# A change to a kernel

A Trainium2 kernel in Tile. Each change is traced through the code before it is run; then its result is given, and at the end why.

## The inputs

From the reference program:

~~~python
D_MODEL = 1024
BATCH = 1
SEQ = 2048
DEPTH = 1
EXPAND = 2
D_MIX = EXPAND * D_MODEL
D_FOURIER = D_MIX // 2
D_GLA = D_MIX - D_FOURIER
N_FOURIER_GROUPS = 4
FOURIER_GROUP = D_FOURIER // N_FOURIER_GROUPS
N_GLA_HEADS = 4
D_GLA_KEY = D_GLA // 2
GLA_HEAD_K = D_GLA_KEY // N_GLA_HEADS
GLA_HEAD_V = D_GLA // N_GLA_HEADS
GATE_RANK = 16
GATE_LOGIT_NORMALIZER = 16.0
CHUNK = 64
EPS = 1e-6
SPLIT_SIZES = (D_FOURIER, D_FOURIER, D_GLA_KEY, D_GLA_KEY, D_GLA, D_GLA, GATE_RANK, GATE_RANK)
D_IN_PROJ = D_FOURIER * 2 + D_GLA_KEY * 2 + D_GLA * 2 + GATE_RANK * 2
kernel_name = "hymba_fnet_bigla_adaln_encoder"
_drawn_inputs = setup_inputs
def setup_inputs(seed: int = 0) -> dict:
    key = jax.random.key(seed)
    ks = jax.random.split(key, 16)
    f32 = jnp.float32
    nrm = lambda k, shape, s: jax.random.normal(k, shape, f32) * s
    return {
        "x": nrm(ks[0], (BATCH, SEQ, D_MODEL), 1.0),
        "c": nrm(ks[1], (BATCH, D_MODEL), 1.0),
        "norm_g": 1.0 + nrm(ks[2], (DEPTH, D_MODEL), 0.02),
        "w_ada": nrm(ks[3], (DEPTH, D_MODEL, 3 * D_MODEL), D_MODEL ** -0.5),
        "b_ada": nrm(ks[4], (DEPTH, 3 * D_MODEL), 0.02),
        "w_in": nrm(ks[5], (DEPTH, D_MODEL, D_IN_PROJ), D_MODEL ** -0.5),
        "w_fmap": nrm(ks[6], (DEPTH, N_FOURIER_GROUPS, FOURIER_GROUP, FOURIER_GROUP), FOURIER_GROUP ** -0.5),
        "w_af": nrm(ks[7], (DEPTH, GATE_RANK, D_GLA_KEY), GATE_RANK ** -0.5),
        "b_af": nrm(ks[8], (DEPTH, D_GLA_KEY), 0.1),
        "w_ab": nrm(ks[9], (DEPTH, GATE_RANK, D_GLA_KEY), GATE_RANK ** -0.5),
        "b_ab": nrm(ks[10], (DEPTH, D_GLA_KEY), 0.1),
        "gla_norm_g": 1.0 + nrm(ks[11], (DEPTH, D_GLA), 0.02),
        "w_out": nrm(ks[12], (DEPTH, D_MIX, D_MODEL), D_MIX ** -0.5),
        "final_g": 1.0 + nrm(ks[13], (D_MODEL,), 0.02),
    }
def setup_inputs(seed=0):
    import zlib
    import numpy as np
    out = dict(_drawn_inputs(seed))
    spreads = {}
    factors = {'norm_g': 3.886, 'b_af': 4.513, 'b_ab': 3.995, 'gla_norm_g': 8.0, 'final_g': 2.733}
    for name, (base, spread) in spreads.items():
        noise = np.random.default_rng([zlib.crc32(name.encode()), seed]).standard_normal(out[name].shape)
        drawn = base * np.exp(spread * noise) if base else spread * noise
        out[name] = __import__('jax').numpy.asarray(drawn.astype(out[name].dtype))
    for name, factor in factors.items():
        out[name] = (out[name] * factor).astype(out[name].dtype)
    return out
~~~

## The kernel

This version passes the check below. Parts that the changes do not touch are left out, as marked.

~~~python
import math
from contextlib import ExitStack
import numpy as np
import concourse.bass as bass
import concourse.bacc as bacc
import concourse.tile as tile
from concourse import mybir
from concourse._compat import with_exitstack
from concourse.bass_utils import run_bass_kernel_spmd
F32 = mybir.dt.float32
F32R = mybir.dt.float32r
BF16 = mybir.dt.bfloat16
U8 = mybir.dt.uint8
AF = mybir.ActivationFunctionType
ALU = mybir.AluOpType
PSUM = bass.MemoryType.PSUM
DRAM = bass.MemoryType.DRAM
P = 128
L = 2048
D = 1024
KT = D // P
NG = 4
WC = 264
EPS = 1e-6
SLOT = {0: (8, None), 8: (9, None), 4: (10, 11), 2: (13, 15), 6: (12, 14),
        5: (1, 5), 3: (0, 4), 1: (3, 7), 7: (2, 6)}
PAIRS = [(0, 8), (1, 2), (3, 4), (5, 6), (7,)]
@with_exitstack
def hybrid_kernel(ctx, tc, i, out):
    nc = tc.nc
    V, S, G, T = nc.vector, nc.scalar, nc.gpsimd, nc.tensor
    def load(dst, src):
        nc.sync.dma_start(dst, src)
    def store(dst, src):
        nc.sync.dma_start(dst, src)
    def split(hi, lo, src):
        S.activation(hi, src, AF.Copy)
        V.tensor_tensor(lo, src, hi.bitcast(F32), ALU.subtract)
    def mm3(ps, terms):
        n = 3 * len(terms)
        k = 0
        for (ah, al, bh, bl) in terms:
            for a, b in ((ah, bh), (ah, bl), (al, bh)):
                T.matmul(ps, a, b, start=(k == 0), stop=(k == n - 1))
                k += 1
    dram = ctx.enter_context(tc.tile_pool(name="dram", bufs=1, space=DRAM))
    qd_ = dram.tile([P, 8, 4, 256], F32, name="q_d")
    kd_ = dram.tile([P, 8, 4, 256], F32, name="k_d")
    vd_ = dram.tile([16, P, 4 * WC], F32, name="v_d")
    rd_ = dram.tile([P, 16, 8, P], F32, name="r_d")
    yd_ = dram.tile([P, 16, 8, P], F32, name="yf_d")
    gd_ = dram.tile([P, L], F32, name="g_d")
    sd_ = dram.tile([16, 2, P, 256], F32, name="sb_d")
    fd_ = dram.tile([P, NG, 1024], F32, name="fold_d")
    gt_ = dram.tile([P, D], F32, name="gate_d")
    wd_ = dram.tile([16, P, D], F32, name="wo_d")
    od_ = dram.tile([16, 2, P, 512], F32, name="ob_d")
    cp = ctx.enter_context(tc.tile_pool(name="const", bufs=1))
    ident = cp.tile([P, P], F32, name="ident")
    ones = cp.tile([P, P], F32, name="ones")
    gs = cp.tile([P, KT], F32, name="gs")
    shift = cp.tile([P, KT], F32, name="shift")
    cact = cp.tile([P, KT], F32, name="cact")
    mhalf = cp.tile([P, 4], F32, name="mhalf")
    gcol = cp.tile([P, KT], F32, name="gcol")
    V.memset(ones[:], 1.0)
    V.memset(mhalf[:], -0.5)
    big = ctx.enter_context(tc.tile_pool(name="big", bufs=8))
    def big_tile(name):
        return big.tile([P, 4096], F32R, tag="big", name=name)
    def big_f32(name):
        return big.tile([P, 4096], F32, tag="big", name=name)
    ph1 = ExitStack()
    wp = ph1.enter_context(tc.tile_pool(name="w", bufs=3, side="right"))
    sp = ph1.enter_context(tc.tile_pool(name="stage", bufs=2, side="right"))
    pj = ph1.enter_context(tc.tile_pool(name="pj", bufs=3, space=PSUM, side="right"))
    fstack = ExitStack()
    up = fstack.enter_context(tc.tile_pool(name="u", bufs=1))
    pf = fstack.enter_context(tc.tile_pool(name="pf", bufs=1, space=PSUM))
    def pj_tile():
        return pj.tile([P, 512], F32, tag="pj", name="pj")
    def load_w_half(src, cols, h, pool=None):
        if pool is None:
            stg = sp.tile([P, 4, WC], F32, tag="wst", name="wst", bufs=1)
        else:
            stg = pool.tile([P, 4, 256], F32, tag="wst0", name="wst", bufs=2)
        load(stg[:, :, 0:cols], src[:, 4 * h:4 * h + 4, :])
        hi = wp.tile([P, 4, WC], F32R, tag="whi", name="whi")
        lo = wp.tile([P, 4, WC], F32R, tag="wlo", name="wlo")
        split(hi[:, :, 0:cols], lo[:, :, 0:cols], stg[:, :, 0:cols])
        return hi, lo
    def load_w(src, cols):
        return [load_w_half(src, cols, h) for h in range(2)]
    def stage_tile():
        return sp.tile([P, 512], F32, tag="st", name="st")
    def evac_q(blk, dst, scale, c, b, ps):
        s = stage_tile()
        S.activation(s[:], ps, AF.Copy, scale=scale)
        store(dst[:, 2 * b:2 * b + 2, 2 * (blk % 2) + c, :], s[:].rearrange("p (a t) -> p a t", a=2))
    hT = []
    with ExitStack() as st_stack:
        st = st_stack.enter_context(tc.tile_pool(name="start", bufs=2))
        ccol = st.tile([P, KT], F32, name="ccol", bufs=1)
        bcol = st.tile([P, KT, 2], F32, name="bcol", bufs=1)
        ng = st.tile([P, KT], F32, name="ng", bufs=1)
# ... lines 106 to 109 left out
        load(gcol[:], i["gla_g"])
        S.activation(cact[:], ccol[:], AF.Silu)
        def new_h(b):
            hT.append(tuple(big_tile(f"hT_{n}{b}")[:].rearrange("p (k t) -> p k t", k=KT) for n in ("hi", "lo")))
            return hT[b]
        def modulate(hi, lo, x, k, n):
            g_, s_ = gs[:, k:k + 1], shift[:, k:k + 1]
            if n != 512 and k in (1, 3, 5, 7):
                V.tensor_scalar(x, x, g_, s_, ALU.mult, ALU.add)
                V.tensor_copy(hi, x)
                V.tensor_tensor(lo, x, hi.bitcast(F32), ALU.subtract)
                return
            S.activation(hi, x, AF.Identity, bias=s_, scale=g_)
            if n == 512:
                rest = st.tile([P, 512], F32, tag="rest", name="rest")
                S.activation(rest[:], hi.bitcast(F32), AF.Identity, bias=s_, scale=-1.0)
                V.scalar_tensor_tensor(lo, x, g_, rest[:], ALU.mult, ALU.add)
            else:
                V.tensor_scalar(x, x, g_, s_, ALU.mult, ALU.add)
                V.tensor_tensor(lo, x, hi.bitcast(F32), ALU.subtract)
        def load_rows(tt):
            xr = st.tile([P, D], F32, tag="xr", name="xr", bufs=2)
            load(xr[:], i["x"][tt * P:(tt + 1) * P, :])
            return xr
        def rms(xr, pin=False):
            ms = st.tile([P, 2], F32, tag="ms", name="ms", bufs=4)
            sq = S.activation(xr[:], xr[:], AF.Square, accum_out=ms[:, 0:1])
            if pin:
                tc.keep_in_program_order(sq)
            G.tensor_scalar(ms[:, 1:2], ms[:, 0:1], 1.0 / D, EPS, ALU.mult, ALU.add)
            rs = st.tile([P, 1], F32, tag="rs", name="rs", bufs=4)
            G.tensor_tensor(rs[:], ms[:, 1:2], mhalf[:, 0:1], ALU.pow)
            return rs
        def load_x(hb):
            b, o = hb // 2, (hb % 2) * 256
            xb = st.tile([P, KT, 256], F32, tag="xb", name="xb", bufs=2)
            load(xb[:], i["xT"][b][:, :, o:o + 256])
            return xb
        def bcast_rstd(pair):
            rb = pf.tile([P, 256], F32, tag="pq", name="rb", bufs=2)
            for t in range(2):
                T.matmul(rb[:, t * P:(t + 1) * P], pair[t][:, 0:1].to_broadcast([P, P]), ident[:],
                         start=True, stop=True)
            return rb
        xt = up.tile([P, KT, 512], F32, tag="U", name="xt")
        ada = [big_f32(f"ada{j}") for j in range(4)]
        fin = big_f32("fold_in")
        fout = big_f32("fold_out")
        tabs = fin[:, 0:1024].rearrange("p (k w) -> p k w", k=2)
        wf = fin[:, 1024:3072].rearrange("p (g k d) -> p g k d", g=NG, k=2)
        def ada_block(j):
            return ada[j // 2][:, (j % 2) * 2048:(j % 2 + 1) * 2048].rearrange("p (k w) -> p k w", k=KT)
        wst0 = []
        def load_wst(h):
            stg = st.tile([P, 4, 256], F32, tag="wst0", name="wst", bufs=2)
            load(stg[:], i["w_in"][0][:, 4 * h:4 * h + 4, :])
            wst0.append(stg)
        for n in range(2):
            load(xt[:, 4 * n:4 * n + 4], i["xT"][0][:, 4 * n:4 * n + 4])
        load(tabs, i["chtab"].rearrange("k p w -> p k w"))
        load(wf[:, 0:2], i["w_fmap"][0:2].rearrange("g (k p) d -> p g k d", p=P))
        load(wf[:, 2:4], i["w_fmap"][2:4].rearrange("g (k p) d -> p g k d", p=P))
        load(ada_block(0), i["w_ada"][0])
        load_wst(0)
        load(ada_block(1), i["w_ada"][1])
        load(ada_block(2), i["w_ada"][2])
        load(ada_block(3), i["w_ada"][3])
        load_wst(1)
        load(ada_block(4), i["w_ada"][4])
        load(ada_block(5), i["w_ada"][5])
        load(ada_block(6), i["w_ada"][6])
        load(ada_block(7), i["w_ada"][7])
        rows = [load_rows(4), load_rows(5)]
        xb = load_x(2)
        def split_wst(h):
            hi = wp.tile([P, 4, WC], F32R, tag="whi", name="whi")
            lo = wp.tile([P, 4, WC], F32R, tag="wlo", name="wlo")
            S.activation(hi[:, :, 0:256], wst0[h][:], AF.Copy)
            KO(V.tensor_tensor(lo[:, :, 0:256], wst0[h][:], hi[:, :, 0:256].bitcast(F32), ALU.subtract))
            w_u0.append((hi, lo))
        p8 = st_stack.enter_context(tc.tile_pool(name="p8", bufs=1, space=PSUM))
        def fold(g):
            for w in range(2):
                ps = p8.tile([P, 2, 256], F32, tag="fold", name="fold")
                for ct in range(2):
                    for k in range(2):
                        T.matmul(ps[:, ct, :], tabs[:, k, w * 256 + ct * P:w * 256 + (ct + 1) * P], wf[:, g, k, :],
                                 start=(k == 0), stop=(k == 1))
                S.activation(fout[:, (2 * g + w) * 512:(2 * g + w + 1) * 512], ps[:].rearrange("p c d -> p (c d)"),
                             AF.Copy)
        KO = tc.keep_in_program_order
        w_u0 = []
        ssum = st.tile([P, 512], F32, tag="ssum", name="ssum", bufs=1)
        for k in range(KT):
# ... lines 204 to 206 left out
            sq = st.tile([P, 512], F32, tag="rest", name="sq")
            S.activation(sq[:], xt[:, k, :], AF.Square)
            KO(V.tensor_tensor(ssum[:], ssum[:], sq[:], ALU.add))
        b1 = st.tile([P, KT], F32, name="b1", bufs=1)
        KO(V.tensor_scalar(b1[:], bcol[:, :, 1], 1.0, None, ALU.add))
        fold(0)
        ss = pf.tile([P, 4], F32, tag="pq", name="ss", bufs=2)
        for t in range(4):
            T.matmul(ss[:, t:t + 1], ssum[:, t * P:(t + 1) * P], ones[:, 0:1], start=True, stop=True)
        ms0 = st.tile([P, 4], F32, name="ms0", bufs=1)
        rs0 = st.tile([P, 4], F32, name="rs0", bufs=1)
        rb0 = st.tile([P, 512], F32, name="rb0", bufs=1)
        accs = {}
        def accum(j):
            wa = ada_block(j)
            acc = accs[j] = st.tile([P, 256], F32, tag="acc", name="acc")
            if False:
                G.tensor_scalar(acc[:], wa[:, 0], cact[:, 0:1], None, ALU.mult)
                for k in range(1, KT):
                    G.tensor_scalar(wa[:, k], wa[:, k], cact[:, k:k + 1], None, ALU.mult)
                    G.tensor_tensor(acc[:], acc[:], wa[:, k], ALU.add)
                return
            KO(V.tensor_scalar(acc[:], wa[:, 0], cact[:, 0:1], None, ALU.mult))
            for k in range(1, KT):
                KO(V.scalar_tensor_tensor(acc[:], wa[:, k], cact[:, k:k + 1], acc[:], ALU.mult, ALU.add))
        hi0, lo0 = new_h(0)
        u_ps = [pj_tile() for _ in range(3)] + [pf.tile([P, 512], F32, tag="mp", name="quad", bufs=2)]
        V.tensor_scalar(ms0[:], ss[:], 1.0 / D, EPS, ALU.mult, ALU.add)
        G.tensor_tensor(rs0[:], ms0[:], mhalf[:], ALU.pow)
        rbp = pf.tile([P, 512], F32, tag="pq", name="rbp", bufs=2)
        for t in range(4):
            T.matmul(rbp[:, t * P:(t + 1) * P], rs0[:, t:t + 1].to_broadcast([P, P]), ident[:], start=True, stop=True)
        S.activation(rb0[:], rbp[:], AF.Copy)
        accum(0)
        split_wst(0)
        fold(1)
        for j in range(KT):
            wa = ada_block(j)
            cps = pf.tile([P, 2], F32, tag="pq", name="cps", bufs=2)
            for w in range(2):
                if j in (2, 4, 6):
                    for k in range(KT):
                        T.matmul(cps[:, w:w + 1], wa[:, k, w * P:(w + 1) * P], cact[:, k:k + 1],
                                 start=(k == 0), stop=(k == KT - 1))
                else:
# ... lines 252 to 254 left out
            KO(V.scalar_tensor_tensor(gs[:, j:j + 1], cps[:, 1:2], b1[:, j:j + 1], ng[:, j:j + 1], ALU.add, ALU.mult))
            g_, s_ = gs[:, j:j + 1], shift[:, j:j + 1]
            hi, lo = hi0[:, j, :], lo0[:, j, :]
            KO(S.activation(hi, xt[:, j, :], AF.Identity, bias=s_, scale=g_))
            rest = st.tile([P, 512], F32, tag="rest", name="rest")
            KO(S.activation(rest[:], hi.bitcast(F32), AF.Identity, bias=s_, scale=-1.0))
            for n in {0: (1,), 1: (3,), 3: (5,), 5: (7,)}.get(j, ()):
                accum(n)
            KO(V.scalar_tensor_tensor(lo, xt[:, j, :], g_, rest[:], ALU.mult, ALU.add))
            if j == 2:
                split_wst(1)
            if j == 5:
                pair = [rms(x, True) for x in rows]
            wh, wl = (x[:, j % 4, 0:256] for x in w_u0[j // 4])
            for t in range(4):
                ts_ = slice(t * P, (t + 1) * P)
                for n, (a, b) in enumerate(((hi[:, ts_], wh), (hi[:, ts_], wl), (lo[:, ts_], wh))):
                    T.matmul(u_ps[t][:, 0:256], a, b, start=(j == 0 and n == 0), stop=(j == KT - 1 and n == 2))
        for g in range(2, NG):
            fold(g)
        for hb in range(2, 8):
            b, o = hb // 2, (hb % 2) * 256
            if hb % 2 == 0:
                new_h(b)
            if hb == 5:
                store(fd_, fout[:].rearrange("p (g w) -> p g w", g=NG))
            if hb > 2:
                rows, xb = [load_rows(2 * hb), load_rows(2 * hb + 1)], load_x(hb)
                pair = [rms(x) for x in rows]
            rb = bcast_rstd(pair)
            if hb == 2:
                for k in range(KT):
                    V.tensor_tensor(xb[:, k], xb[:, k], rb[:], ALU.mult)
            else:
                rbs = st.tile([P, 1, 256], F32, tag="rbs", name="rbs")
                S.activation(rbs[:, 0], rb[:], AF.Copy)
                for n in range(2):
                    xh = xb[:, 4 * n:4 * n + 4]
                    G.tensor_tensor(xh, xh, rbs[:].to_broadcast([P, 4, 256]), ALU.mult)
            for k in range(KT):
                modulate(hT[b][0][:, k, o:o + 256], hT[b][1][:, k, o:o + 256], xb[:, k, :], k, 256)
    def proj_tok(src, cols, evac, w=None, first=0):
        w = w or load_w(src, cols)
        for tt in range(first, 16):
            b, o = tt // 4, (tt % 4) * P
            ps = pj_tile()
            mm3(ps[:, 0:cols],
                [(hT[b][0][:, k, o:o + P], hT[b][1][:, k, o:o + P],
                  w[k // 4][0][:, k % 4, 0:cols], w[k // 4][1][:, k % 4, 0:cols]) for k in range(KT)])
            evac(tt, ps[:, 0:cols])
    def proj_col(src, evac, first=0):
        w = load_w(src, 256)
        for b in range(first, 4):
            for c in range(2):
                ps = pj_tile()
                cs = slice(c * P, (c + 1) * P)
                mm3(ps[:],
                    [(w[k // 4][0][:, k % 4, cs], w[k // 4][1][:, k % 4, cs],
                      hT[b][0][:, k, :], hT[b][1][:, k, :]) for k in range(KT)])
                evac(c, b, ps[:])
    def do_q(blk, dst, scale, first=0):
        proj_col(i["w_in"][blk], lambda c, b, ps: evac_q(blk, dst, scale, c, b, ps), first)
    def do_r(blk):
        def evac(c, b, ps):
            s = stage_tile()
            V.tensor_copy(s[:], ps)
            store(rd_[:, 4 * b:4 * b + 4, 2 * (blk - 12) + c, :], s[:].rearrange("p (a t) -> p a t", a=4))
        proj_col(i["w_in"][blk], evac)
    def do_v(j):
        def evac(tt, ps):
            s = stage_tile()
            S.activation(s[:, 0:WC], ps, AF.Copy)
            store(vd_[tt, :, j * WC:(j + 1) * WC], s[:, 0:WC])
        proj_tok(i["w_v"][j], WC, evac)
    fp = None
    fconst = {}
    def stage1(U, h):
        hs = slice(h * P, (h + 1) * P)
        Tt = fp.tile([P, 8, P], F32, tag="T", name="T")
        r, t, c = math.sqrt(0.5), math.tan(math.pi / 8), math.cos(math.pi / 8)
        def X(a, b=None):
            return U[:, a:(a + 1 if b is None else b), hs]
        def W(a, b=None):
            return Tt[:, a:(a + 1 if b is None else b), :]
        def add(o, a, b):
            V.tensor_tensor(o, a, b, ALU.add)
        def sub(o, a, b):
            V.tensor_tensor(o, a, b, ALU.subtract)
        def fma(o, a, s, b):
            V.scalar_tensor_tensor(o, a, s, b, ALU.mult, ALU.add)
        def fms(o, a, s, b):
            V.scalar_tensor_tensor(o, a, s, b, ALU.mult, ALU.subtract)
        add(W(0, 8), X(0, 8), X(8, 16))
        sub(X(0, 8), X(0, 8), X(8, 16))
# ... lines 349 to 383 left out
    def fold_maps(g):
        stg = fp.tile([P, 2, 2, 256], F32, tag="T", name="wmst")
        load(stg[:].rearrange("p w c d -> p (w c d)"), fd_[:, g, :])
        wm = fp.tile([P, 2, 2, 2, 256], F32R, tag="wm", name="wm")
        for w in range(2):
            split(wm[:, 0, :, w, :], wm[:, 1, :, w, :], stg[:, w])
        return wm
    def gate_sums():
        acc = fp.tile([P, D], F32, tag="T", name="gacc")
        load(acc[:], i["b_gate"])
        for k in range(KT):
            wa = fp.tile([P, D], F32, tag=("gp", "PQ")[k % 2], name="gwa")
            load(wa[:], i["w_gate"][k * P:(k + 1) * P, :])
            V.scalar_tensor_tensor(acc[:], wa[:], cact[:, k:k + 1], acc[:], ALU.mult, ALU.add)
        return acc
    def gate_row(acc):
        g = fp.tile([P, D], F32, tag="gp", name="gate")
        for h in range(2):
            ps = pf.tile([P, 512], F32, tag="mp", name="gps", bufs=2)
            tc.keep_in_program_order(T.matmul(ps[:], ones[:], acc[:, h * 512:(h + 1) * 512], start=True, stop=True))
            S.activation(g[:, h * 512:(h + 1) * 512], ps[:], AF.Copy)
        store(gt_, g[:])
    def scale_out_weights(ks):
        g = fp.tile([P, D], F32, tag="gp", name="gater")
        load(g[:], gt_)
        for k in ks:
            w = fp.tile([P, 2, D], F32, tag="PQ", name="wos")
            load(w[:], i["w_out"][k * P:(k + 2) * P, :].rearrange("(a p) d -> p a d", p=P))
            for a in range(2):
                if k < 8:
                    G.tensor_tensor(w[:, a], w[:, a], g[:], ALU.mult)
                else:
                    V.scalar_tensor_tensor(w[:, a], w[:, a], gcol[:, k + a - 8:k + a - 7], g[:], ALU.mult, ALU.mult)
            store(wd_[k:k + 2].rearrange("a p d -> p a d"), w[:])
    def fourier(g, U, Z):
# ... lines 419 to 422 left out
        for pair in PAIRS:
            np_ = len(pair)
            PQ = fp.tile([P, 2, 2, 2, 2, P], F32R, tag="PQ", name="PQ")
            for j, l1 in enumerate(pair):
                a, bq = SLOT[l1]
                gp = fp.tile([P, 2, 2, 256], F32R, tag="gp", name="gp")
                if l1 == 0:
                    split(gp[:, 0, 0, :], gp[:, 1, 0, :], U[:, a, :])
                else:
                    tt = fp.tile([P, 2, 2, 256], F32, tag="T", name="tw")
                    c_, s_, n_ = (tw[:, l1 - 1, q:q + 1] for q in range(3))
                    if l1 == 8:
                        V.tensor_scalar(tt[:, 0, 0, :], U[:, a, :], c_, None, ALU.mult)
                        V.tensor_scalar(tt[:, 0, 1, :], U[:, a, :], s_, None, ALU.mult)
                    else:
                        V.tensor_scalar(tt[:, 1, 0, :], U[:, a, :], c_, None, ALU.mult)
                        V.tensor_scalar(tt[:, 1, 1, :], U[:, a, :], s_, None, ALU.mult)
                        V.scalar_tensor_tensor(tt[:, 0, 0, :], U[:, bq, :], n_, tt[:, 1, 0, :], ALU.mult, ALU.add)
                        V.scalar_tensor_tensor(tt[:, 0, 1, :], U[:, bq, :], c_, tt[:, 1, 1, :], ALU.mult, ALU.add)
                    split(gp[:, 0], gp[:, 1], tt[:, 0])
                pq = pf.tile([P, 2, 2, P], F32, tag="pq", name="pq", bufs=2)
                for ct in range(2):
                    cs = slice(ct * P, (ct + 1) * P)
                    terms = [(gp[:, 0, 0, cs], gp[:, 1, 0, cs], thi[:, 128:384], tlo[:, 128:384])]
                    if l1 != 0:
                        terms.append((gp[:, 0, 1, cs], gp[:, 1, 1, cs], thi[:, 0:256], tlo[:, 0:256]))
                    mm3(pq[:, ct].rearrange("p a t -> p (a t)"), terms)
                split(PQ[:, 0, :, :, j, :], PQ[:, 1, :, :, j, :], pq[:])
            def terms_of(w, q, dt):
                ds_ = slice(dt * P, (dt + 1) * P)
                res = []
                for ct in range(2):
                    if np_ == 2:
                        m = [PQ[:, hl, ct, q, :, :] for hl in range(2)]
                    else:
                        m = [PQ[:, hl, ct, :, 0, :] for hl in range(2)]
                    res.append((wm[:, 0, ct, w, ds_], wm[:, 1, ct, w, ds_], m[0], m[1]))
                return res
            for dt in range(2):
                zv = Z[:, dt, :].rearrange("p (l s) -> p s l", s=16)
                A = pf.tile([P, 2, 2, P], F32, tag="mp", name="mapA", bufs=2)
# ... lines 464 to 475 left out
                cm = fp.tile([P, 4, 2, P], F32, tag="T", name="cm")
                S.activation(cm[:, 0, 0:np_, :], bv, AF.Copy)
                V.tensor_tensor(cm[:, 1, 0:np_, :], av, cm[:, 0, 0:np_, :], ALU.add)
                V.tensor_tensor(cm[:, 2, 0:np_, :], av, cm[:, 0, 0:np_, :], ALU.subtract)
                V.tensor_tensor(z1, z1, cm[:, 1, 0:np_, :], ALU.mult)
                V.tensor_tensor(z2, z2, cm[:, 2, 0:np_, :], ALU.mult)
        for dt in range(2):
            store(yd_[:, :, 2 * g + dt, :], Z[:, dt, :].rearrange("p (s t) -> p s t", t=P))
    def do_u(g, w=None):
        U = up.tile([P, 16, 256], F32, tag="U", name="U")
        def evac(tt, ps):
            S.activation(U[:, tt, :], ps, AF.Copy)
        if g == 0:
            for t in range(4):
                evac(t, u_ps[t][:, 0:256])
        proj_tok(i["w_in"][g], 256, evac, w, 4 if g == 0 else 0)
        return U
    def do_z(g):
        Z = fp.tile([P, 2, L], F32, tag="Z", name="Z")
        def evac(c, b, ps):
            S.activation(Z[:, c, b * 512:(b + 1) * 512], ps, AF.Silu)
        proj_col(i["w_in"][4 + g], evac)
        return Z
    others = [[lambda: do_q(8, qd_, P ** -0.5), lambda: do_q(9, qd_, P ** -0.5)],
              [lambda: do_q(10, kd_, 1.0), lambda: do_q(11, kd_, 1.0)],
              [lambda: do_v(0), lambda: do_v(1)],
              [lambda: do_v(2), lambda: do_v(3)]]
    for g in range(NG):
        U = do_u(g, w_u0 if g == 0 else None)
        if fp is None:
            fp = fstack.enter_context(tc.tile_pool(name="f", bufs=1))
            thi = fp.tile([P, 384], F32R, name="thi")
            tlo = fp.tile([P, 384], F32R, name="tlo")
            tw = fp.tile([P, 8, 3], F32, name="tw")
            tt = fp.tile([P, 384], F32, tag="T", name="tabstg")
# ... lines 511 to 514 left out
        Z = do_z(g)
        fourier(g, U, Z)
        if g == 0:
            acc = gate_sums()
        if g in (1, 2):
            scale_out_weights(([4, 6, 8], [10, 12, 14])[g - 1])
        for f in others[g]:
            f()
        if g == 0:
            gate_row(acc)
            scale_out_weights([0, 2])
    fstack.close()
    gc = ctx.enter_context(tc.tile_pool(name="gconst", bufs=1))
    pg = ctx.enter_context(tc.tile_pool(name="pg", bufs=1, space=PSUM))
    gb = ph1.enter_context(tc.tile_pool(name="gback", bufs=1, side="right"))
    wab = [gc.tile([P, 512], F32R, name="wabf"), gb.tile([P, 512], F32R, name="wabb")]
    reset = gc.tile([P, 512], BF16, name="reset", bufs=1)
    mask = gc.tile([P, 256], U8, name="mask", bufs=1)
    V.memset(reset[:], 1.0)
    V.memset(reset[:].rearrange("p (c j) -> p c j", j=64)[:, :, 0:1], 0.0)
    with tc.tile_pool(name="ginit", bufs=1) as gi:
        sel = gi.tile([P, 2], F32, name="sel")
        load(sel[:], i["sel"])
        mf = gi.tile([P, 256], F32, name="mf")
        load(mf[:], i["mask"])
        V.tensor_copy(mask[:], mf[:])
        for h in range(2):
            cs = slice(h * 512, (h + 1) * 512)
            wst = gi.tile([P, 512], F32, name="wabs")
            load(wst[:], i["w_ab"][:, cs])
            hi = gi.tile([P, 512], F32R, name="wabhi")
            lo = gi.tile([P, 512], F32, name="wablo")
            split(hi[:], lo[:], wst[:])
            V.tensor_scalar(lo[:], lo[:], sel[:, 0:1], None, ALU.mult)
            V.scalar_tensor_tensor(wab[h][:], hi[:].bitcast(F32), sel[:, 1:2], lo[:], ALU.mult, ALU.add)
        for q in range(4):
            gl = gi.tile([P, 4, 32], F32, name="gl")
            load(gl[:], vd_[4 * q:4 * q + 4, :, D:D + 32].rearrange("s p c -> p s c"))
            g3 = gi.tile([P, 4, 3, 32], F32, name="g3")
            for j in range(3):
                V.tensor_copy(g3[:, :, j, :], gl[:])
            ps = pg.tile([P, 512], F32, tag="tr", name="gtr")
            for t in range(4):
                T.transpose(ps[0:96, t * P:(t + 1) * P], g3[:, t].rearrange("p a c -> p (a c)"), ident[:])
            gt = gi.tile([P, 512], F32, name="gt")
            S.activation(gt[0:96, :], ps[0:96, :], AF.Copy)
            V.tensor_copy(gt[96:128, :].rearrange("p (a t) -> p a t", a=4),
                          ones[96:128, :].rearrange("p (a t) -> p a t", a=1).to_broadcast([32, 4, P]))
            store(gd_[:, q * 512:(q + 1) * 512], gt[:])
    gp_ = ctx.enter_context(tc.tile_pool(name="gla", bufs=2))
    def gates(blk):
        gf = gp_.tile([P, 256], F32, name="gf", bufs=1)
        load(gf[:], gd_[:, blk * 256:(blk + 1) * 256])
        gt = gp_.tile([P, 256], F32R, tag="gt", name="gt")
        S.activation(gt[:], gf[:], AF.Copy)
        V.tensor_tensor(gt[32:64, :], gf[32:64, :], gt[32:64, :].bitcast(F32), ALU.subtract)
        return gt
    def pin_exp_ln(ins):
        with tc.issue_after(ins):
            S.preload_act_table_set("natural_log_exp_and_others")
    def prework(d, blk, hp, gt):
        qi = gp_.tile([P, 512], F32, tag="qi", name="qi")
        load(qi[:], qd_[:, blk, 2 * hp:2 * hp + 2, :].rearrange("p h t -> p (h t)"))
        ki = gp_.tile([P, 512], F32, tag="ki", name="ki")
        load(ki[:], kd_[:, blk, 2 * hp:2 * hp + 2, :].rearrange("p h t -> p (h t)"))
        lg = pg.tile([P, 512], F32, tag="lg", name="lg")
# ... lines 581 to 583 left out
        a = gp_.tile([P, 512], F32, tag="pa", name="pa", bufs=1)
        b = gp_.tile([P, 512], F32, tag="pb", name="pb", bufs=1)
        ab = S.activation(a[:], lg[:], AF.Abs)
        if d == 1 and blk == 7 and hp == 0:
            pin_exp_ln(ab.ins)
        S.activation(a[:], a[:], AF.Exp, scale=-1.0)
        S.activation(a[:], a[:], AF.Ln, bias=1.0)
        V.scalar_tensor_tensor(a[:], lg[:], 0.0, a[:], ALU.min, ALU.subtract)
        if d == 0:
            V.tensor_tensor_scan(b[:], reset[:], a[:], 0.0, ALU.mult, ALU.add)
# ... lines 594 to 598 left out
        sm = gp_.tile([P, 6, 8], F32, tag="sm", name="sm")
# ... lines 600 to 602 left out
        S.activation(eref, ref, AF.Exp, scale=1.0 / 16)
        V.tensor_tensor(b8, b8, sm[:, 0, :, None].to_broadcast([P, 8, 64]), ALU.subtract)
        S.activation(a[:], b[:], AF.Exp, scale=1.0 / 16)
        V.tensor_copy(ekl, a8[:, :, ls])
# ... lines 607 to 612 left out
        Q = gp_.tile([P, 4, 192], F32, tag="Q", name="Q")
        K = gp_.tile([P, 4, 192], F32, tag="K", name="K")
        def slots(X):
            return X[:].rearrange("p g (c j) -> p g c j", j=64)
        def four(x):
            return x[:].rearrange("p (g c j) -> p g c j", c=2, j=64)
        def bc(x):
            return x.rearrange("p (g c o) -> p g c o", c=2, o=1).to_broadcast([P, 4, 2, 64])
# ... lines 621 to 624 left out
        def eb(c):
            return e2[:, :, c:c + 1].to_broadcast([P, 4, 64])
# ... lines 627 to 629 left out
    def scores(d, pre, s):
        qi, ki, Q, K, _ = pre
        ps = pg.tile([P, 2, 192], F32, tag="sc", name="sc")
        kof, qof = (0, 128) if d == 0 else (64, 0)
        for h in range(2):
            g = 2 * h + s
            c0 = h * 256 + s * P
            T.matmul(ps[:, h, 0:128], ki[:, c0:c0 + P], qi[:, c0:c0 + P], start=True, stop=True)
            T.matmul(ps[:, h, 128:192], K[:, g, kof:kof + P], Q[:, g, qof:qof + 64], start=True, stop=True)
        return ps
    def update(d, pre, s, v, state, first):
        K, dec = pre[3], pre[4]
        kof = 64 if d == 0 else 0
        tp = pg.tile([P, 512], F32, tag="tr", name="ktr")
        kth = gp_.tile([P, 2, P], F32R, tag="kth", name="kth", bufs=1)
        ktl = gp_.tile([P, 2, P], F32R, tag="ktl", name="ktl", bufs=1)
# ... lines 646 to 648 left out
        up_ = pg.tile([P, 2, 256], F32, tag="big", name="upd", bufs=2)
        for h in range(2):
            hs = slice(h * 256, (h + 1) * 256)
            mm3(up_[:, h, :], [(kth[:, h, :], ktl[:, h, :], v[0][:, hs], v[1][:, hs])])
        for h in range(2):
# ... lines 654 to 659 left out
    def load_v(sc, hp):
        v = gp_.tile([P, 512], F32, tag="v", name="v", bufs=2)
        load(v[:], vd_[sc, :, hp * 512:(hp + 1) * 512])
        vh = gp_.tile([P, 512], F32R, tag="vh", name="vh")
        vl = gp_.tile([P, 512], F32R, tag="vl", name="vl")
        S.activation(vh[:], v[:], AF.Copy)
        G.tensor_tensor(vl[:], v[:], vh[:].bitcast(F32), ALU.subtract)
        return vh, vl
    def states():
        return [gp_.tile([P, 2, 256], F32, tag=f"state{h}", name=f"state{h}", bufs=1) for h in range(2)]
    st_b = states()
    gt_next = gates(7)
    for blk in range(7, -1, -1):
# ... lines 673 to 675 left out
        for hp in range(2):
            pre = prework(1, blk, hp, gt)
            for s in (1, 0):
# ... lines 679 to 681 left out
                sb = gp_.tile([P, 2, P], F32, tag="S", name="sb")
                S.activation(sb[:], ps[:, :, 0:128], AF.Copy)
                V.tensor_copy(sb[64:128, :, 0:64], ps[64:128, :, 128:192])
                store(sd_[sc, hp], sb[:].rearrange("p h t -> p (h t)"))
                if sc != 15:
                    ob = pg.tile([P, 2, 256], F32, tag="big", name="ob", bufs=2)
# ... lines 688 to 690 left out
                    obs = gp_.tile([P, 512], F32, tag="o", name="obs")
                    S.activation(obs[:], ob[:].rearrange("p h t -> p (h t)"), AF.Copy)
                    store(od_[sc, hp], obs[:])
                if sc != 0:
# ... lines 695 to 697 left out
    def core_fwd(sc, pre, st_f):
        s = sc % 2
        os_ = []
        for hp in range(2):
            v = load_v(sc, hp)
            sb = gp_.tile([P, 2, P], F32, tag="S", name="sf")
# ... lines 704 to 707 left out
            sh = gp_.tile([P, 2, P], F32R, tag="sh", name="sh", bufs=1)
            sl = gp_.tile([P, 2, P], F32R, tag="sl", name="sl", bufs=1)
            split(sh[:], sl[:], sb[:])
            on = pg.tile([P, 2, 256], F32, tag="big", name="on", bufs=2)
            for h in range(2):
                hs = slice(h * 256, (h + 1) * 256)
                for k, (a_, b_) in enumerate(((sh, v[0]), (sh, v[1]), (sl, v[0]))):
                    T.matmul(on[:, h, :], a_[:, h, :], b_[:, hs], start=(k == 0), stop=(sc == 0 and k == 2))
                if sc != 0:
                    T.matmul(on[:, h, :], pre[hp][2][:, 2 * h + s, 0:128], st_f[hp][:, h, :],
                             start=False, stop=True)
            o = gp_.tile([P, 512], F32, tag="o", name="o")
            onf = on[:].rearrange("p h t -> p (h t)")
# ... lines 721 to 724 left out
            else:
                V.tensor_copy(o[:], onf)
            os_.append(o)
        return os_
    st_f = states()
# ... lines 730 to 734 left out
    def split_out_weights(j, stages):
        hi, lo = big_tile(f"wo_hi{j}"), big_tile(f"wo_lo{j}")
        wo.append((hi, lo))
        for m in range(4):
            w = stages[m % len(stages)]()
            load(w, wd_[4 * j + m])
            cs = slice(m * D, (m + 1) * D)
            S.activation(hi[:, cs], w, AF.Copy)
            (G if m in (1, 3) else V).tensor_tensor(lo[:, cs], w, hi[:, cs].bitcast(F32), ALU.subtract)
    def st_io():
        return op.tile([P, D], F32, tag="io", name="wot", bufs=1)[:]
    def st_w(tag):
        pool = sp if tag == "wst" else wp
        def make():
            t = pool.tile([P, 4 * WC], F32, tag=tag, name="wot", **({"bufs": 1} if tag == "wst" else {}))
            return t[:, 0:D]
        return make
# ... lines 752 to 754 left out
    op = ctx.enter_context(tc.tile_pool(name="out", bufs=2, side="right"))
    po = ctx.enter_context(tc.tile_pool(name="po", bufs=3, space=PSUM, side="right"))
    def st_io2():
        return op.tile([P, D], F32, tag="io2", name="wot", bufs=1)[:]
    def rstd(ss, n, width):
        r = op.tile([P, 4], F32, tag="rstd", name="rstd", bufs=4)
        G.tensor_scalar(r[:, 0:n], ss, 1.0 / width, EPS, ALU.mult, ALU.add)
        G.tensor_tensor(r[:, 0:n], r[:, 0:n], mhalf[:, 0:n], ALU.pow)
        return r
    def load_sr(sc):
        sr = op.tile([P, 8, P], F32, tag="sr", name="sr", bufs=1)
        load(sr[:], rd_[:, sc])
        pin_exp_ln(S.activation(sr[:], sr[:], AF.Silu).ins)
        return sr
    def tail_fwd(sc, os_, sr):
        halves = []
        for hp in range(2):
            o = os_[hp]
            ss = op.tile([P, 2], F32, tag="ss", name="ss", bufs=4)
            for h in range(2):
                jk = op.tile([P, 256], BF16, tag="jk", name="jk", bufs=1)
                S.activation(jk[:], o[:, h * 256:(h + 1) * 256], AF.Square, accum_out=ss[:, h:h + 1])
            r = rstd(ss[:], 2, 256)
            for h in range(2):
                V.tensor_scalar(o[:, h * 256:(h + 1) * 256], o[:, h * 256:(h + 1) * 256], r[:, h:h + 1], None,
                                ALU.mult)
            tp = pg.tile([P, 4, P], F32, tag="tr", name="otr")
# ... lines 782 to 785 left out
            hi = op.tile([P, 4, P], F32R, tag="ghi", name="ghi", bufs=3)
            lo = op.tile([P, 4, P], F32R, tag="glo", name="glo", bufs=3)
            split(hi[:], lo[:], y)
            halves.append((hi, lo))
        return halves
    def load_yf(sc):
        yf = []
        for hp in range(2):
            y = op.tile([P, 4, P], F32, tag="y", name="y", bufs=1)
            load(y[:], yd_[:, sc, 4 * hp:4 * hp + 4, :])
            hi = op.tile([P, 4, P], F32R, tag="fhi", name="fhi", bufs=3)
            lo = op.tile([P, 4, P], F32R, tag="flo", name="flo", bufs=2)
            split(hi[:], lo[:], y[:])
            yf.append((hi, lo))
        return yf
    def out_tile(sc, ygh, yf=None):
        ys = (yf or load_yf(sc)) + ygh
        x = op.tile([P, D], F32, tag="io", name="xr", bufs=1)
        load(x[:], i["x"][sc * P:(sc + 1) * P, :])
        ps = [po.tile([P, 512], F32, tag="po", name="po") for _ in range(2)]
        ss = op.tile([P, 2], F32, tag="ss", name="ss", bufs=4)
        def products(k, n, first, last):
            j, m = divmod(k, 4)
            yh, yl = (t[:, m, :] for t in ys[j])
            for a, lows in ((yh, (0, 1)), (yl, (0,))):
                for h in n:
                    cs = slice(m * D + h * 512, m * D + (h + 1) * 512)
                    for q in lows:
                        T.matmul(ps[h][:], a, wo[j][q][:, cs], start=(first and a is yh and q == 0),
                                 stop=(last and a is yl))
        def residual(n):
            xs = x[:, n * 512:(n + 1) * 512]
            V.tensor_tensor(xs, xs, ps[n][:], ALU.add)
            S.activation(ps[n][:], xs, AF.Square, accum_out=ss[:, n:n + 1])
        if sc == 15:
            for k in range(12):
                products(k, (0, 1), k == 0, False)
            for n in range(2):
                for k in range(12, 16):
                    products(k, (n,), False, k == 15)
                residual(n)
        else:
# ... lines 828 to 832 left out
        r = rstd(ss[:, 0:1], 1, D)
        for cs in ((slice(0, 512), slice(512, D)) if sc == 15 else (slice(0, D),)):
            V.scalar_tensor_tensor(x[:, cs], x[:, cs], r[:, 0:1], fg[:, cs], ALU.mult, ALU.mult)
            (S if cs.start else nc.sync).dma_start(out[sc * P:(sc + 1) * P, cs], x[:, cs])
    sr = load_sr(0)
    yf = load_yf(0)
    split_out_weights(3, [st_io2, st_io])
    fg = op.tile([P, D], F32, tag="io2", name="fg", bufs=1)
    load(fg[:], i["final_g"])
    pending = None
    for sc in range(16):
        if sc:
            os_ = core_fwd(sc, pre, st_f)
        if sc % 2 and sc != 15:
            gt = gates(sc // 2 + 1)
            pre = [prework(0, sc // 2 + 1, hp, gt) for hp in range(2)]
        if pending is not None:
            out_tile(*pending)
        yg = tail_fwd(sc, os_, sr if sc == 0 else load_sr(sc))
        pending = (sc, yg, yf if sc == 0 else None)
    out_tile(*pending)
def _tables():
# ... lines 855 to 865 left out
    t = np.arange(P)
    mask = ((t[:, None] // 64 == t[None, :] // 64) & (t[:, None] <= t[None, :])).astype(np.float32)
    sel = np.zeros((P, 2))
    lo_rows = (t >= 64) & (t < 96) | (t == 97)
    sel[lo_rows, 0] = 1
    sel[~lo_rows & (t < 97), 1] = 1
    f = lambda z: np.ascontiguousarray(z, dtype=np.float32)
    return {"seqtab": f(seq), "tw": f(tw), "chtab": f(ch), "mask": np.concatenate([mask, mask], axis=1),
            "sel": f(sel), "ident": np.eye(P, dtype=np.float32)}
def kernel(x, c, norm_g, w_ada, b_ada, w_in, w_fmap, w_af, b_af, w_ab, b_ab, gla_norm_g, w_out, final_g):
    A = lambda z: np.ascontiguousarray(np.asarray(z))
    x, c, norm_g, w_ada, b_ada, w_in, w_fmap = map(A, (x, c, norm_g, w_ada, b_ada, w_in, w_fmap))
    w_af, b_af, w_ab, b_ab, gla_norm_g, w_out, final_g = map(
        A, (w_af, b_af, w_ab, b_ab, gla_norm_g, w_out, final_g))
    f32 = x.dtype
    col = lambda z, n: A(z.reshape(n, P).T)
    ins = _tables()
    ins["x"] = A(x[0])
# ... lines 884 to 886 left out
    ins["gla_g"] = col(gla_norm_g[0], KT)
    ss = w_ada[0, :, 0:2 * D].reshape(KT, P, 2, KT, P)
    ins["w_ada"] = A(ss.transpose(3, 1, 0, 2, 4).reshape(KT, P, KT, 256))
    ins["w_gate"] = A(w_ada[0, :, 2 * D:])
    ins["b_col"] = A(b_ada[0, 0:2 * D].reshape(2, KT, P).transpose(2, 1, 0))
    bg = np.zeros((P, D), f32)
    bg[0] = b_ada[0, 2 * D:]
    ins["b_gate"] = bg
    win = w_in[0]
    nov = np.concatenate([win[:, 0:3072], win[:, 4096:5120]], axis=1)
    ins["w_in"] = A(nov.reshape(KT, P, 16, 256).transpose(2, 1, 0, 3))
    wv = np.concatenate([win[:, 3072:4096], win[:, 5120:5152]], axis=1)
    ins["w_v"] = A(wv.reshape(KT, P, 4, WC).transpose(2, 1, 0, 3))
# ... lines 900 to 908 left out
    ins["w_out"] = w_out[0]
    ins["final_g"] = A(np.broadcast_to(final_g[None, :], (P, D)))
    nc = bacc.Bacc("TRN2", target_bir_lowering=False, num_devices=1, dynamic_dma_scratch_size=1024)
    aps, arrays = {}, {}
    for n, a in ins.items():
        arrays[f"in_{n}"] = a
        aps[n] = nc.dram_tensor(f"in_{n}", a.shape, mybir.dt.from_np(a.dtype), kind="ExternalInput").ap()
    o = nc.dram_tensor("out_0_dram", (L, D), F32, kind="ExternalOutput").ap()
# ... lines 917 to 921 left out
~~~

## The check

Each version is built for the chip and then run in the instruction-level simulator with its race detector on. The run must end, and the outputs must be finite and agree with the reference within bounds. A version can fail by a data race, a semaphore race, a deadlock, NaN or inf, wrong values, a read of memory that it has not written, or a refusal by the build. The simulator fills memory that was never written with NaN and refuses most reads of bytes that still belong to an earlier tile. Tile gives a tile its slot at its first write; tiles of one tag take their slots in the order in which the code first writes them, while other ready work may be reordered; a deadlock over slots is found when the kernel is built.

## Change 1, to the kernel above

~~~diff
--- before.py
+++ after.py
@@ -152,9 +152,19 @@
                          start=True, stop=True)
             return rb
         xt = up.tile([P, KT, 512], F32, tag="U", name="xt")
-        ada = [big_f32(f"ada{j}") for j in range(4)]
+        ada = [big_f32(f"ada{j}") for j in range(3)]
         fin = big_f32("fold_in")
         fout = big_f32("fold_out")
+        wq = big_tile("wq")[:].rearrange("p (a k w) -> p a k w", a=2, k=KT)
+        wqst = []
+        def load_wq(h):
+            stg = st.tile([P, 4, 256], F32, tag="xr", name="wqst", bufs=2)
+            load(stg[:], i["w_in"][8][:, 4 * h:4 * h + 4, :])
+            wqst.append(stg)
+        def split_wq(h):
+            hi, lo = (wq[:, a, 4 * h:4 * h + 4] for a in range(2))
+            S.activation(hi, wqst[h][:], AF.Copy)
+            G.tensor_tensor(lo, wqst[h][:], hi.bitcast(F32), ALU.subtract)
         tabs = fin[:, 0:1024].rearrange("p (k w) -> p k w", k=2)
         wf = fin[:, 1024:3072].rearrange("p (g k d) -> p g k d", g=NG, k=2)
         def ada_block(j):
@@ -173,10 +183,14 @@
         load_wst(0)
         load(ada_block(1), i["w_ada"][1])
         load(ada_block(2), i["w_ada"][2])
+        load_wq(0)
         load(ada_block(3), i["w_ada"][3])
         load_wst(1)
         load(ada_block(4), i["w_ada"][4])
         load(ada_block(5), i["w_ada"][5])
+        load_wq(1)
+        hi0, lo0 = new_h(0)
+        ada.append(big_f32("ada3"))
         load(ada_block(6), i["w_ada"][6])
         load(ada_block(7), i["w_ada"][7])
         rows = [load_rows(4), load_rows(5)]
@@ -220,16 +234,10 @@
         def accum(j):
             wa = ada_block(j)
             acc = accs[j] = st.tile([P, 256], F32, tag="acc", name="acc")
-            if False:
-                G.tensor_scalar(acc[:], wa[:, 0], cact[:, 0:1], None, ALU.mult)
-                for k in range(1, KT):
-                    G.tensor_scalar(wa[:, k], wa[:, k], cact[:, k:k + 1], None, ALU.mult)
-                    G.tensor_tensor(acc[:], acc[:], wa[:, k], ALU.add)
-                return
             KO(V.tensor_scalar(acc[:], wa[:, 0], cact[:, 0:1], None, ALU.mult))
             for k in range(1, KT):
                 KO(V.scalar_tensor_tensor(acc[:], wa[:, k], cact[:, k:k + 1], acc[:], ALU.mult, ALU.add))
-        hi0, lo0 = new_h(0)
+        q_ps = [pf.tile([P, 512], F32, tag=t, name="q0", bufs=2) for t in ("mp", "pq")]
         u_ps = [pj_tile() for _ in range(3)] + [pf.tile([P, 512], F32, tag="mp", name="quad", bufs=2)]
         V.tensor_scalar(ms0[:], ss[:], 1.0 / D, EPS, ALU.mult, ALU.add)
         G.tensor_tensor(rs0[:], ms0[:], mhalf[:], ALU.pow)
@@ -261,8 +269,12 @@
             for n in {0: (1,), 1: (3,), 3: (5,), 5: (7,)}.get(j, ()):
                 accum(n)
             KO(V.scalar_tensor_tensor(lo, xt[:, j, :], g_, rest[:], ALU.mult, ALU.add))
+            if j == 1:
+                split_wq(0)
             if j == 2:
                 split_wst(1)
+            if j == 3:
+                split_wq(1)
             if j == 5:
                 pair = [rms(x, True) for x in rows]
             wh, wl = (x[:, j % 4, 0:256] for x in w_u0[j // 4])
@@ -270,6 +282,12 @@
                 ts_ = slice(t * P, (t + 1) * P)
                 for n, (a, b) in enumerate(((hi[:, ts_], wh), (hi[:, ts_], wl), (lo[:, ts_], wh))):
                     T.matmul(u_ps[t][:, 0:256], a, b, start=(j == 0 and n == 0), stop=(j == KT - 1 and n == 2))
+            for c in range(2):
+                cs = slice(c * P, (c + 1) * P)
+                for n, (a, b) in enumerate(((wq[:, 0, j, cs], hi), (wq[:, 1, j, cs], hi), (wq[:, 0, j, cs], lo))):
+                    T.matmul(q_ps[c][:], a, b, start=(j == 0 and n == 0), stop=(j == KT - 1 and n == 2))
+        for c in range(2):
+            evac_q(8, qd_, P ** -0.5, c, 0, q_ps[c][:])
         for g in range(2, NG):
             fold(g)
         for hb in range(2, 8):
@@ -496,7 +514,7 @@
             S.activation(Z[:, c, b * 512:(b + 1) * 512], ps, AF.Silu)
         proj_col(i["w_in"][4 + g], evac)
         return Z
-    others = [[lambda: do_q(8, qd_, P ** -0.5), lambda: do_q(9, qd_, P ** -0.5)],
+    others = [[lambda: do_q(8, qd_, P ** -0.5, 1), lambda: do_q(9, qd_, P ** -0.5)],
               [lambda: do_q(10, kd_, 1.0), lambda: do_q(11, kd_, 1.0)],
               [lambda: do_v(0), lambda: do_v(1)],
               [lambda: do_v(2), lambda: do_v(3)]]
~~~

### Trace

1. Diff hunks, in order.
 - Hunk 1: `ada` shrinks to three tiles at this point. `wq` is a new `big` tile, F32R, seen as [P, 2, 8, 256]. `load_wq` stages into [P, 4, 256] F32 tiles of tag `xr` (bufs 2). `split_wq(h)` writes k = 4h..4h+3 of both halves, with ScalarE for the high part and GpSimd for the low part.
 - Hunk 2: `load_wq(0)` and `load_wq(1)` join the sync queue. `new_h(0)` moves ahead of the `ada3` tile, which is now appended.
 - Hunk 3: the dead `if False` branch goes. `q_ps` takes one `mp` and one `pq` PSUM tile.
 - Hunk 4: `split_wq(0)` at j == 1 and `split_wq(1)` at j == 3.
 - Hunk 5: in every trip of j, six matmuls read `wq[:, *, j, cs]` and `hi`/`lo` into `q_ps[c]`. After the loop comes `evac_q(8, ..., c, 0, ...)`.
 - Hunk 6: `do_q(8, ..., 1)` starts at b = 1.

2. `big` slots by first write. There are 8 slots, and calls to tile() do not count. The writes in code order are:
 - fin (`load(tabs...)`), ada0 (block 0), ada1 (block 2), ada2 (block 4), ada3 (block 6)
 - fout (fold(0)), hi0 (j = 0), lo0 (j = 0)
 - wq (its first writer is `split_wq(0)`), the ninth tile.
 Does the ninth find a free slot? ada0 holds blocks 0 and 1. `accum(0)` stands before the loop, and `accum(1)` comes at j = 0 through `{0: (1,), ...}`. Direct matmul reads of an ada block happen only for j in (2, 4, 6). So ada0's readers end in trip 0, before `split_wq(0)` in trip 1. No slot cycle arises from the writes.
 ada3 is the fifth first write, so its loads wait for nothing.

3. Later `big` tiles. hb = 2 needs two slots, and ada1 and ada2 are free after block 5's accum at j = 3 and the block 4 matmuls at j = 4. hb = 4 can take ada3 (block 6 at j = 6, block 7's accum at j = 5) and wq, whose last read is at j = 7. hb = 6 takes fin and fout, read last by fold(3) and by the `fd_` store at hb == 5. This holds.

4. `xr` slots. The first writes are wqst0, wqst1, rows[0], rows[1], and each is 4096 bytes, as [P, D] is. rows[0] waits for `split_wq(0)` and rows[1] for `split_wq(1)`. In code order these loads stand behind blocks 6 and 7, and `load_x(2)` is behind them. Does a split need anything queued after the rows? The splits read only wqst tiles and the high part they have just written, and need ada0's slot. `rms(x, True)` at j == 5 comes after both splits in code. No cycle here.

5. PSUM. `pj` takes 3 banks, `pq` 2, `mp` 2 and `fold` 1 (2 × 256 fp32 = 2 KiB), so 8 banks as before. `mp` holds q_ps[0] and u_ps[3], and nothing else uses `mp` until `fourier`.
 For `pq`, the first writes are ss, rbp, cps(0), q_ps[1], cps(1), and so on. q_ps[1] keeps one slot through the loop, and the cps tiles rotate through the other. cps(1) waits for cps(0)'s readers, which belong to trip 0. That serialises work but terminates. After `evac_q`, `rb` has both slots again.
 Each q tile is [P, 512] F32, exactly one bank, and the one accumulation group in it starts at j == 0, n == 0.

6. Operand rules for the new instructions. GpSimd's subtract reads SBUF wqst and `hi.bitcast(F32)` and writes SBUF, so no PSUM is involved. The matmul stationary operand is 128 columns of F32R, and the moving operand is [P, 512] F32R. Both are legal shapes, and one output bank suffices.

7. Who writes `wq` before each read? Run the loop by hand.
 - j = 0: `hi` and `lo` are written for column block 0. `accum(1)` runs. `if j == 1:` is false and `if j == 3:` is false. The u matmuls run. Then, for c = 0 and n = 0, `T.matmul(q_ps[c][:], a, b, start=(j == 0 and n == 0), ...)` takes a = `wq[:, 0, 0, 0:128]`. The other terms take `wq[:, 1, 0, cs]` and, with `lo`, `wq[:, 0, 0, cs]` again.
 - j = 1: `split_wq(0)` writes `wq[:, 0, 0:4]` and `wq[:, 1, 0:4]`, then the matmuls read k = 1.
 - j = 3: `split_wq(1)` writes k = 4..7, and the matmuls read k = 3, already present.
 - j = 4: k = 4 is read and has been written. j = 7: k = 7 is written.
 The j = 0 read is therefore the open case.

8. Is there any other writer of `wq` ahead of trip 0? `load_wq(0)` writes only `stg`, which is tile `wqst`, not `wq`. The definition `wq = big_tile("wq")[:].rearrange(...)` writes nothing. `split_wq` is called nowhere before the loop. Left-out lines 252 to 254 begin in the ada `else` branch of the cps loop and predate `wq`. They are unchanged by the diff, so they cannot name it.
 So all six matmuls of trip 0 read a tile with no write traced before them.

9. Could dependency tracking move the split ahead of these reads? The tracker records RAW, WAR and WAW in the order traced. A read traced first makes the later split a WAR successor, so the split is put after the read, never before it. The `j == 1` placement therefore cannot be rescued by reordering. At the j = 0 read the tile has no contents of its own: its bytes are untouched memory or whatever an earlier tile left, since all eight slots are taken by other tiles about then.
 Either way this is a read of memory that was not written under that name. If it got through, NaN or a wrong k = 0 term in q for b = 0 would follow, but only after this read.

10. Remaining places. `evac_q(8, qd_, P ** -0.5, c, 0, ...)` stores to `dst[:, 0:2, c, :]`, as `do_q` did for b = 0, and `do_q(..., 1)` covers b = 1..3, so coverage is complete. The stage tiles come from `sp`, which is open. `hi` and `lo` are [P, 512] for block b = 0, matching `hT[0][..][:, k, :]`. The removed `if False` branch carried no wait.

11. Weighing. Slots, PSUM and staging close without a fault. The certain fault is step 7's: trip j = 0 reads `wq[:, :, 0, cs]`, while `split_wq(0)` stands under `if j == 1`. It holds on every schedule. The forecast is a refusal over a read of never-written or foreign bytes. A build-time slot stall for the unwritten ninth tile, or NaN, is less likely to be the first report.

Verdict before the run: it reads memory that it has not written, or goes out of bounds (chance of passing: 3 in 100).

### Result

The version read memory that it had not written, or went out of bounds.

~~~text
RuntimeError: Attempt to read data for sbuf tensor wq_116 (id: 22) accessed memory that's potentially conflicting with
  - ada0_111 (line 72, id: 17)
~~~

## Trying a fix

Step 7 found this fault. `wq_116` is the ninth `big` tile, read in trip j = 0 while `split_wq(0)` waits for j == 1; the bytes named belong to `ada0_111`. The split can stand in trip 0, after `accum(1)`, the last use of `ada0`, and before the q matmuls.

~~~diff
--- before.py
+++ after.py
@@ -270,5 +270,5 @@
                 accum(n)
             KO(V.scalar_tensor_tensor(lo, xt[:, j, :], g_, rest[:], ALU.mult, ALU.add))
-            if j == 1:
+            if j == 0:
                 split_wq(0)
             if j == 2:
~~~

Both halves of `wq` for k = 0 to 3 are now written before trip 0 reads them, and `split_wq(1)` at j == 3 still precedes k = 4. The write waits for `accum(1)`, which needs nothing from the q matmuls, and for `wqst`, queued before the rows. The remaining risk is a slot stall or a second fault in the new PSUM rotation that the refusal hid; the counts of eight `big` slots and two `pq` banks argue against it. Chance of passing: 87 in 100.

The patched version passed the check.

The pass confirms that `split_wq(0)` in trip 0 supplies the data in time and that `ada0`'s slot is free for it without a deadlock. It cures the fault and keeps the whole change; the patched version was not run on a chip. The trip-0 q matmuls now wait for the split, which their data needs, and through it for `accum(1)`, which the shared slot needs. `split_wq(1)` at j == 3 already precedes its first reader, so no other place needs mending.

## Why change 1 failed

The rule comes from the check's text: a tile gets its slot at its first write, and most reads of bytes that still belong to an earlier tile are refused. Before the change the eight `big` tiles of this phase fitted the eight slots, and the u matmuls read only `hi` and `lo` written earlier in the same trip, with `split_wst(0)` ahead of the loop.

A chip would be harmed too. By the code, those matmuls would use modulation weights, or other bytes not from `wq`, as the k = 0 query weights. The first 512 tokens of query block 8 would be wrong.

The trace in hindsight. Step 7 decided it by running trip 0 by hand, and steps 8 and 9 closed the two escapes, another writer and a reordered split. Step 2's placing of `wq` in ada0's slot matches the pair in the message. Its claim that direct reads of ada blocks occur only for j in (2, 4, 6) rested partly on the left-out `else` branch. The first result settles step 11's doubt between a build-time stall, NaN and a refused read. The slot, PSUM and staging passes of steps 2 to 5 are supported by the patched version, which keeps the order of `ada3` and of the row loads and ends without a deadlock.

To carry over. When a split or staging call is placed inside an unrolled loop behind a trip condition, run the trips by hand from trip 0 and check that every slice read in each was written earlier in code order. For a tile in a fully occupied tag, also count first writes and compare the holders' last uses to see whose slot it inherits.
